# A change to a kernel

A Trainium2 kernel in raw Bass. Each change is traced through the code before it is run; then its result is given, and at the end why.

## The inputs

From the reference program:

~~~python
D_MODEL = 1024
BATCH = 1
SEQ = 512
DEPTH = 1
CONV_CH = D_MODEL
CONV_WIDTH = 31
HEAD_DIM = 64
N_Q_HEADS = D_MODEL // HEAD_DIM
N_KV_HEADS = N_Q_HEADS // 8
GROUP = N_Q_HEADS // N_KV_HEADS
WINDOW = 128
ROT_DIM = HEAD_DIM // 4
ROPE_THETA = 500000.0
W_CONV_COLS = 2 * CONV_CH
W_Q_COLS = N_Q_HEADS * HEAD_DIM
W_KV_COLS = N_KV_HEADS * HEAD_DIM
W_GATE_COLS = 2 * D_MODEL
IN_COLS = W_CONV_COLS + W_Q_COLS + 2 * W_KV_COLS + W_GATE_COLS
N_EXPERTS = 32
TOP_K = 4
D_EXPERT = D_MODEL
SWIGLU_LIMIT = 7.0
SWIGLU_ALPHA = 1.702
EXPERT_BLOCK = 128
RMS_EPS = 1e-5
LN_EPS = 1e-5
kernel_name = "hybrid_conformer_swa_sink_moe_block"
F32 = jnp.float32
_drawn_inputs = setup_inputs
def setup_inputs(seed: int = 0) -> dict:
    key = jax.random.key(seed)
    ks = jax.random.split(key, 20)
    L, D, C, E, F = DEPTH, D_MODEL, CONV_CH, N_EXPERTS, D_EXPERT
    nrm = lambda k, shape, fan: jax.random.normal(k, shape, F32) * (fan ** -0.5)
    x = jax.random.normal(ks[0], (BATCH, SEQ, D), F32)
    positions = jnp.broadcast_to(jnp.arange(SEQ, dtype=jnp.int32), (BATCH, SEQ))
    return {
        "x": x,
        "positions": positions,
        "g_mix_norm": 1.0 + 0.02 * jax.random.normal(ks[1], (L, D), F32),
        "w_in": nrm(ks[2], (L, D, IN_COLS), D),
        "w_dw": nrm(ks[3], (L, CONV_WIDTH, C), CONV_WIDTH),
        "b_dw": 0.01 * jax.random.normal(ks[4], (L, C), F32),
        "g_conv_ln": 1.0 + 0.02 * jax.random.normal(ks[5], (L, C), F32),
        "b_conv_ln": 0.01 * jax.random.normal(ks[6], (L, C), F32),
        "w_conv_out": nrm(ks[7], (L, C, D), C),
        "attn_sinks": 0.5 * jax.random.normal(ks[8], (L, N_Q_HEADS), F32),
        "w_attn_out": nrm(ks[9], (L, N_Q_HEADS * HEAD_DIM, D), N_Q_HEADS * HEAD_DIM),
        "w_out": nrm(ks[10], (L, D, D), D),
        "g_ffn_norm": 1.0 + 0.02 * jax.random.normal(ks[11], (L, D), F32),
        "w_router": nrm(ks[12], (L, D, E), D),
        "b_router": 0.01 * jax.random.normal(ks[13], (L, E), F32),
        "w_mlp1": nrm(ks[14], (L, E, D, 2 * F), D),
        "b_mlp1": 0.01 * jax.random.normal(ks[15], (L, E, 2 * F), F32),
        "w_mlp2": nrm(ks[16], (L, E, F, D), F),
        "b_mlp2": 0.01 * jax.random.normal(ks[17], (L, E, D), F32),
        "g_final": 1.0 + 0.02 * jax.random.normal(ks[18], (D,), F32),
    }
def setup_inputs(seed=0):
    import zlib
    import numpy as np
    out = dict(_drawn_inputs(seed))
    spreads = {}
    factors = {'b_conv_ln': 2.803, 'attn_sinks': 5.901, 'b_mlp1': 8.0, 'b_mlp2': 8.0, 'g_final': 2.906}
    for name, (base, spread) in spreads.items():
        noise = np.random.default_rng([zlib.crc32(name.encode()), seed]).standard_normal(out[name].shape)
        drawn = base * np.exp(spread * noise) if base else spread * noise
        out[name] = __import__('jax').numpy.asarray(drawn.astype(out[name].dtype))
    for name, factor in factors.items():
        out[name] = (out[name] * factor).astype(out[name].dtype)
    return out
~~~

## The kernel

This version passes the check below. Parts that the changes do not touch are left out, as marked.

~~~python
from contextlib import ExitStack
import numpy as np
import concourse.bass as bass
from concourse import mybir
F32 = mybir.dt.float32
BF16 = mybir.dt.bfloat16
I32 = mybir.dt.int32
ALU = mybir.AluOpType
ACT = mybir.ActivationFunctionType
AX = mybir.AxisListType
P = 128
D = 1024
SEQ = 512
TT = SEQ // P
KB = D // P
TAPS = 31
HALO = TAPS - 1
CW = SEQ + HALO
HEADS = 16
KV = 2
HD = 64
WIN = 128
SCALE = HD ** -0.5
EPS = 1e-5
E = 32
TOPK = 4
CAP = 96
G = 32
NG = CAP // G
FC = 256
LIMIT = 7.0
ALPHA = 1.702
MORE = (SEQ * TOPK) // CAP
NSLOT = 4
NU = 16
C_CONV, C_Q, C_KV, C_GATE, C_COUT, C_AOUT, C_WOUT, N_CHUNK = 0, 16, 24, 28, 44, 52, 60, 68
SKIP = 27
def used(n):
    return n + 1 if isinstance(n, int) and n < SKIP else n
def loads(n):
    return n // NSLOT + 1 - (n > SKIP and n % NSLOT == SKIP % NSLOT)
K_ID, K_MEAN, K_ONE, K_ROT, K_MASK = 0, 128, 256, 384, 512
K_FREQ = K_MASK + 512
K_HALFPI = K_FREQ + 1
K_PAD = K_HALFPI + 1
K_ROW = K_PAD + NG
K_P = K_ROW + NG
K_W = K_P + 1
B_TRI, B_ONE, B_SLOT = 0, 128, 256
HOT = NG * P + CAP
B_TOK = B_SLOT + HOT
B_W = B_TOK + TT * 3
V_DW, V_BDW, V_GLN, V_BLN, V_GMIX, V_BR = 0, 248, 256, 264, 272, 280
V_W = 281
TWO_PI = 2.0 * np.pi
PI_A = 6.28125
PI_B = float(np.floor((TWO_PI - PI_A) * 2**20) / 2**20)
PI_C = float(TWO_PI - PI_A - PI_B)
ROUND = 1.5 * 2.0**23
MASKED = -1e30
UNROUTED = 4096.0
class Tensors:
    pass
class Chain:
    def __init__(self, eng, sem):
        self.eng, self.sem, self.n = eng, sem, 0
    def add(self, ins):
        ins.then_inc(self.sem, 1)
        self.n += 1
    def sync(self, back=0, base=0):
        self.eng.wait_ge(self.sem, base + self.n - back)
    def link(self, ins, base=0):
        self.add(ins)
        self.sync(0, base)
def at(ap3, i):
    return ap3[:, bass.ds(i, 1), :].rearrange("p a n -> p (a n)")
def halves(ap, n):
    return ap.rearrange("p (a n) -> p a n", n=n)
def dense_half(nc, t):
    bank = t.bank
    ident = t.kf[:, K_ID:K_ID + P]
    eps = t.eps[:, 0:1]
    with nc.Block() as block:
        @block.sync
        def _(sp):
            sp.dma_start(t.kf[:, :], t.d_kf).then_inc(t.s_const, 16)
            for q in range(4):
                sp.dma_start(t.xT[:, 2 * q:2 * q + 2, :], t.d_xT[:, 2 * q:2 * q + 2, :]).then_inc(t.s_xT[q], 16)
            for s in range(NSLOT):
                sp.dma_start(t.wring[:, s, :], t.d_dense[s]).then_inc(t.s_w[s], 16)
            with sp.Fori(1, C_KV // NSLOT) as r:
                for s in range(NSLOT):
                    sp.wait_ge(t.s_prod, (r - 1) * NSLOT + s + 1)
                    sp.dma_start(t.wring[:, s, :], t.d_dense[bass.ds(r * NSLOT + s, 1)].rearrange("a p n -> (a p) n")).then_inc(t.s_w[s], 16)
            for n in range(C_KV, C_GATE + NSLOT):
                if n != SKIP:
                    if n - NSLOT != SKIP:
                        sp.wait_ge(t.s_prod, used(n - NSLOT))
                    sp.dma_start(t.wring[:, n % NSLOT, :], t.d_dense[n]).then_inc(t.s_w[n % NSLOT], 16)
            with sp.Fori(C_GATE // NSLOT + 1, N_CHUNK // NSLOT) as r:
                for s in range(NSLOT):
                    sp.wait_ge(t.s_prod, (r - 1) * NSLOT + s)
                    sp.dma_start(t.wring[:, s, :], t.d_dense[bass.ds(r * NSLOT + s, 1)].rearrange("a p n -> (a p) n")).then_inc(t.s_w[s], 16)
            sp.wait_ge(t.s_stat, 3)
            sp.wait_ge(t.s_ln, KB)
            sp.dma_start(t.h[:, :, :], t.d_x.rearrange("(a p) d -> p a d", p=P)).then_inc(t.s_x, 16)
            sp.wait_ge(t.s_merge, 2 * KB)
            for k in range(KB):
                sp.dma_start(t.w1[:, k, :], t.d_w1[0, k * P:(k + 1) * P, :]).then_inc(t.s_w1[k], 16)
            for j in range(4):
                sp.dma_start(t.w2[:, j, :, :], t.d_w2[0, j * FC:(j + 1) * FC, :].rearrange("(a p) n -> p a n", p=P)).then_inc(t.s_w2[j], 16)
            for j in range(TT):
                sp.wait_ge(t.s_u2, j + 1)
                sp.dma_start(t.d_u2[j * P:(j + 1) * P, :], t.u2[:, j, :]).then_inc(t.s_u2out, 16)
            sp.wait_ge(t.s_list, 1)
            sp.dma_start(t.d_list, t.listcol[:, :]).then_inc(t.s_listout, 16)
            sp.wait_ge(t.s_listout, 16)
            sp.dma_start(t.lists[:, :], t.d_list.rearrange("p c -> (p c)").unsqueeze(0)).then_inc(t.s_listin, 16)
            for j in range(TT):
                sp.wait_ge(t.s_acc, 2 * j + 2)
                sp.dma_start(t.d_acc[j * P:(j + 1) * P, :], t.h[:, j, :]).then_inc(t.s_accout, 16)
            sp.wait_ge(t.s_listin, 16)
            sp.wait_ge(t.s_u2out, 16 * TT)
            sp.wait_ge(t.s_accout, 16 * TT)
        @block.gpsimd
        def _(pool):
            pool.memset(t.cT[:, :, 0:HALO], 0.0).then_inc(t.s_zero, 1)
            pool.memset(t.kT[:, :, 0:WIN], 0.0).then_inc(t.s_zero, 1)
            pool.memset(t.v[:, 0, :], 0.0).then_inc(t.s_zero, 1)
            pool.wait_ge(t.s_rope, 2)
            pool.memset(t.zrow[:, :], 0.0).then_inc(t.s_zero, 1)
            pool.wait_ge(t.s_zero, 4)
            pool.dma_start(t.d_acc[SEQ:SEQ + P, :], t.zrow[:, :]).then_inc(t.s_scat, 48)
        @block.scalar
        def _(act):
# ... lines 136 to 150 left out
            with act.Fori(0, C_Q // NSLOT) as r:
                for s in range(2):
                    act.wait_ge(t.s_prod, r * 4 + s * 2 + 1)
                    act.activation(t.cT[:, bass.ds(r * 2 + s, 1), HALO:CW].rearrange("p a n -> p (a n)"), bank[2 * s][:, :], ACT.Copy).then_inc(t.s_evac, 1)
                    act.wait_ge(t.s_prod, r * 4 + s * 2 + 2)
                    act.activation(at(t.gates, r * 2 + s + KB), bank[2 * s + 1][:, :], ACT.Sigmoid).then_inc(t.s_evac, 1)
# ... lines 157 to 210 left out
        def _(pe):
            def product(out, s, rhs):
                for k in range(KB):
                    mm = pe.matmul(out, t.wring[:, s, k * P:(k + 1) * P], rhs[:, k, :], start=(k == 0), stop=(k == KB - 1))
                mm.then_inc(t.s_prod, 1)
# ... lines 216 to 240 left out
            for n in range(C_GATE, C_COUT):
                s = n % NSLOT
                pe.wait_ge(t.s_w[s], 16 * loads(n))
                pe.wait_ge(t.s_evac, n - 3 if n < C_GATE + 3 else n - NSLOT)
                product(bank[s][:, :], s, t.uT)
                i = n - C_GATE
# ... lines 247 to 359 left out
        def _(dve):
# ... lines 361 to 371 left out
            step.link(dve.tensor_scalar(t.ang[:, :], t.ang[:, :], 3.1415925, -3.1415925, ALU.min, ALU.max))
            dve.tensor_scalar(t.cos[:, :], t.ang[:, :], -1.0, None, ALU.mult).then_inc(t.s_ang, 1)
            dve.wait_ge(t.s_ang, 1)
            dve.tensor_tensor(t.cos[:, :], t.cos[:, :], t.ang[:, :], ALU.max).then_inc(t.s_ang, 1)
            dve.wait_ge(t.s_root, 1)
            step.link(dve.reciprocal(t.rstd[:, :], t.rstd[:, :]))
# ... lines 378 to 385 left out
                def tap(k):
                    return t.cT[:, bass.ds(i, 1), k:k + SEQ].rearrange("p a n -> p (a n)")
                def weight(k):
                    return t.chan[:, bass.ds(i * TAPS + V_DW + k, 1)]
# ... lines 390 to 412 left out
            for k in range(KB):
                dve.tensor_tensor(t.cv[:, k, :], t.cv[:, k, :], bank[6][:, :], ALU.subtract).then_inc(t.s_cent, 1)
            dve.wait_ge(t.s_cent, KB)
            dve.wait_ge(t.s_root, 2)
# ... lines 417 to 466 left out
            for j in range(TT):
                for c in range(2):
                    dve.tensor_tensor(t.h[:, j, c * SEQ:(c + 1) * SEQ], t.h[:, j, c * SEQ:(c + 1) * SEQ], bank[2 * j + c][:, :], ALU.add).then_inc(t.s_h, 1)
            dve.wait_ge(t.s_h, 2 * TT)
            dve.wait_ge(t.s_late, 32)
# ... lines 472 to 478 left out
            dve.wait_ge(t.s_route, 1)
            dve.tensor_scalar(t.lT[:, :], bank[4][:, 0:P], t.chan[:, V_BR:V_BR + 1], None, ALU.add).then_inc(t.s_lt, 1)
            dve.wait_ge(t.s_route, 2)
            step.link(dve.tensor_copy(t.logits[:, :, :], halves(bank[5][:, 0:P], E)))
            for j in range(TT):
                step.add(dve.max(t.top[:, j, :], t.logits[:, j, :]))
            step.sync()
            dve.tensor_scalar(t.nv1[:, :].unsqueeze(2), t.top[:, :, 0:1], -1.0, None, ALU.mult).then_inc(t.s_top, 1)
            v4 = t.top[:, :, TOPK - 1:TOPK].to_broadcast([P, TT, E])
            step.add(dve.tensor_tensor(t.sel[:, :, :], t.logits[:, :, :], v4, ALU.is_gt))
            step.link(dve.tensor_tensor(t.tie[:, :, :], t.logits[:, :, :], v4, ALU.is_equal))
            step.link(dve.tensor_reduce(t.room[:, :], t.sel[:, :, :], AX.X, ALU.add))
            step.link(dve.tensor_scalar(t.room[:, :], t.room[:, :], -1.0, float(TOPK), ALU.mult, ALU.add))
            for j in range(TT):
                step.add(dve.tensor_tensor_scan(t.rank[:, j, :], t.kf[:, K_ONE:K_ONE + E], t.tie[:, j, :], 0.0, ALU.mult, ALU.add))
# ... lines 494 to 499 left out
            step.link(dve.tensor_tensor(t.gate[:, :, :], t.gexp[:, :, :], t.sel[:, :, :], ALU.mult))
            step.link(dve.tensor_reduce(t.room[:, :], t.gate[:, :, :], AX.X, ALU.add))
            step.link(dve.reciprocal(t.room[:, :], t.room[:, :]))
            dve.tensor_tensor(t.gate[:, :, :], t.gate[:, :, :], t.room[:, :].unsqueeze(2).to_broadcast([P, TT, E]), ALU.mult).then_inc(t.s_gate, 1)
            dve.wait_ge(t.s_route, 4)
            step.link(dve.tensor_scalar(t.tie[:, :, :], t.sel[:, :, :], -UNROUTED, UNROUTED, ALU.mult, ALU.add))
            step.add(dve.tensor_tensor(t.place[:, :, :], halves(bank[6][:, 0:TT * E], E), t.tie[:, :, :], ALU.add))
            step.link(dve.tensor_copy(t.cnt[:, :], bank[7][:, 0:E]))
            step.link(dve.tensor_scalar(t.more[:, :], t.cnt[:, :], float(CAP), None, ALU.is_gt))
            for m in range(2, -(-SEQ // CAP)):
                step.link(dve.scalar_tensor_tensor(t.more[:, :], t.cnt[:, :], float(CAP * m), t.more[:, :], ALU.is_gt, ALU.add))
            step.link(dve.tensor_tensor_scan(t.run[:, :], t.kf[:, K_ONE:K_ONE + E], t.more[:, :], 0.0, ALU.mult, ALU.add))
            extra, own, before, isx = (t.tmp[:, c:c + 1] for c in range(4))
            pnum = t.kf[:, K_P:K_P + 1]
            step.link(dve.tensor_scalar(extra, pnum, float(E), None, ALU.subtract))
            step.add(dve.tensor_scalar(isx, pnum, float(E), None, ALU.is_ge))
            step.link(dve.tensor_scalar(t.below[:, :], t.run[:, :], extra, None, ALU.is_le))
            step.link(dve.tensor_reduce(own, t.below[:, :], AX.X, ALU.add))
            step.link(dve.tensor_tensor(t.below[:, :], t.below[:, :], t.more[:, :], ALU.mult))
            step.link(dve.tensor_reduce(before, t.below[:, :], AX.X, ALU.add))
            step.link(dve.tensor_scalar(own, own, float(E - 1), pnum, ALU.min, ALU.subtract))
            step.link(dve.tensor_tensor(own, own, isx, ALU.mult))
            step.add(dve.tensor_scalar(t.listcol[:, 0:1], own, pnum, None, ALU.add))
            step.link(dve.tensor_tensor(extra, extra, before, ALU.subtract))
            step.link(dve.tensor_scalar(extra, extra, 1.0, float(CAP), ALU.add, ALU.mult))
            step.link(dve.tensor_tensor(extra, extra, isx, ALU.mult))
            step.link(dve.tensor_scalar(t.listcol[:, 1:2], t.run[:, E - 1:E], float(E), None, ALU.add))
            dve.sem_inc(t.s_list, 1)
            dve.tensor_scalar(t.diag[:, :], ident, extra, None, ALU.mult).then_inc(t.s_diag, 1)
            for j in range(TT):
                step.add(dve.tensor_copy(t.bring[:, j, :, 0:3], t.kb[:, B_TOK + 3 * j:B_TOK + 3 * j + 3].unsqueeze(1).to_broadcast([P, E, 3])))
            dve.wait_ge(t.s_gate, 1)
            dve.wait_ge(t.s_route, 5)
            step.add(dve.tensor_copy(t.gT[:, :], bank[5][:, P:2 * P]))
            step.link(dve.tensor_copy(t.bring[:, :, :, 3], t.gate[:, :, :]))
            dve.sem_inc(t.s_gT, 1)
            step.link(dve.tensor_tensor(t.gate[:, :, :], t.gate[:, :, :], t.bring[:, :, :, 3], ALU.subtract))
            step.link(dve.tensor_copy(t.bring[:, :, :, 4], t.gate[:, :, :]))
            step.link(dve.tensor_tensor(t.gate[:, :, :], t.gate[:, :, :], t.bring[:, :, :, 4], ALU.subtract))
            step.link(dve.tensor_copy(t.bring[:, :, :, 5], t.gate[:, :, :]))
            for j in range(TT):
                for c in range(2):
                    dve.wait_ge(t.s_bias, 2 * j + c + 1)
                    dve.tensor_tensor(t.h[:, j, c * SEQ:(c + 1) * SEQ], t.h[:, j, c * SEQ:(c + 1) * SEQ], bank[2 * (j % 2) + c][:, :], ALU.add).then_inc(t.s_acc, 1)
            dve.wait_ge(t.s_first, 1)
            dve.tensor_copy(t.first[:, :], bank[4][:, 0:P]).then_inc(t.s_efirst, 1)
def mixture(nc, t):
    bank = t.bank
    ident = t.kf[:, K_ID:K_ID + P]
    PT, PX, PY = (5, 0, 1), (3, 4), (6, 7)
    with nc.Block() as block:
        def expert_of(eng, i):
            return eng.value_load(t.lists[0:1, bass.ds(i * 2, 1)], min_val=0, max_val=E - 1)
        def block_count(eng):
            return eng.value_load(t.lists[0:1, 1:2], min_val=E, max_val=E + MORE)
        @block.sync
        def _(sp):
            n = block_count(sp)
            with sp.Fori(0, n - 1) as i:
                e = expert_of(sp, i + 1)
                for k in range(KB):
                    sp.wait_ge(t.s_w1used, i * KB + k + 1)
                    sp.dma_start(t.w1[:, k, :], t.d_w1[bass.ds(e, 1), k * P:(k + 1) * P, :].rearrange("a p n -> (a p) n")).then_inc(t.s_w1[k], 16)
                for j in range(4):
                    sp.wait_ge(t.s_w2used, i * 4 + j + 1)
                    sp.dma_start(t.w2[:, j, :, :], t.d_w2[bass.ds(e, 1), j * FC:(j + 1) * FC, :].rearrange("e (a p) n -> p (e a) n", p=P)).then_inc(t.s_w2[j], 16)
        @block.gpsimd
        def _(pool):
            n = block_count(pool)
            def gather():
                pool.indirect_dma_start(out=t.xg[:, :], out_offset=None, in_=t.d_u2, in_offset=bass.IndirectOffsetOnAxis(ap=t.gidx[:, 0:1], axis=0)).then_inc(t.s_gather, 16)
            pool.wait_ge(t.s_gidx, 1)
            gather()
            with pool.Fori(0, n) as i:
                pool.wait_ge(t.s_gidx, i + 2)
                pool.wait_ge(t.s_xt, i * 2 + 2)
                pool.sem_inc(t.s_go, 1)
                gather()
                for g in range(NG):
                    pool.wait_ge(t.s_ysb, i * NG + g + 2)
                    pool.wait_ge(t.s_sidx, i + 1)
                    pool.sem_inc(t.s_go, 1)
                    pool.indirect_dma_start(out=t.d_acc4, out_offset=bass.IndirectOffsetOnAxis(ap=t.sidx[:, g:g + 1], axis=0), in_=t.ysb[:, g, :],
                                            in_offset=None, compute_op=ALU.add).then_inc(t.s_scat, 16)
            pool.wait_ge(t.s_gather, n * 16 + 16)
            pool.wait_ge(t.s_scat, n * 48 + 48)
        @block.scalar
        def _(act):
            n = block_count(act)
            def turn(i):
                act.wait_ge(t.s_xt, i * 2 + 1)
                act.activation(t.xe[:, 0:4, :], halves(bank[PX[0]][:, 0:4 * CAP], CAP), ACT.Copy).then_inc(t.s_xe, 1)
            act.dma_start(t.b1[:, :], t.d_b1[0]).then_inc(t.s_b1, 16)
            turn(0)
            with act.Fori(0, n) as i:
                for g in range(NG):
                    act.wait_ge(t.s_glu, i * NG + g + 1)
                    act.activation(t.sig[:, g, :], t.hb[:, g, 0:FC], ACT.Sigmoid, scale=ALPHA).then_inc(t.s_sig, 1)
                e = expert_of(act, i + 1)
                act.dma_start(t.b1[:, :], t.d_b1[bass.ds(e, 1)].rearrange("a p n -> (a p) n")).then_inc(t.s_b1, 16)
                turn(i + 1)
                act.wait_ge(t.s_scat, i * 48 + 48)
                for g in range(NG):
                    if g < NG - 1:
                        act.wait_ge(t.s_y, i * (NG - 1) + g + 1)
                    else:
                        act.wait_ge(t.s_w2used, i * 4 + 4)
                    act.activation(t.ysb[:, g, :], bank[PY[g % 2]][:, 0:FC], ACT.Copy, scale=t.sgate[:, bass.ds(i * NG + g, 1)]).then_inc(t.s_ysb, 1)
            act.wait_ge(t.s_b1, n * 16 + 16)
            act.sem_inc(t.s_go, 1)
        @block.tensor
        def _(pe):
            n = block_count(pe)
            def dispatch(i):
                e = expert_of(pe, i)
                pe.wait_ge(t.s_hot, i + 1)
                for g in range(NG):
                    for j in range(TT):
                        pe.matmul(bank[5][:, 8 * g:8 * g + 6], t.hot[:, j, g * P:(g + 1) * P], t.bring[:, j, bass.ds(e, 1), :].rearrange("p a n -> p (a n)"),
                                  start=(j == 0), stop=(j == TT - 1))
                for j in range(TT):
                    mm = pe.matmul(bank[5][0:CAP, 32:35], t.hot[:, j, NG * P:], t.bring[:, j, bass.ds(e, 1), 0:3].rearrange("p a n -> p (a n)"),
                                   start=(j == 0), stop=(j == TT - 1), tile_position=(0, 0))
                mm.then_inc(t.s_disp, 1)
            def turn(i):
                pe.wait_ge(t.s_gather, i * 16 + 16)
                for c in range(2):
                    for x in range(4):
                        k = 4 * c + x
                        mm = pe.transpose(bank[PX[c]][:, x * CAP:(x + 1) * CAP], t.xg[:, k * P:(k + 1) * P], ident[0:CAP, 0:CAP])
                    mm.then_inc(t.s_xt, 1)
            def up(k, g):
                for c in range(4):
                    cols = t.w1[:, k, :].rearrange("p (a n) -> p a n", a=2)[:, :, c * FC:(c + 1) * FC]
                    mm = pe.matmul(halves(bank[g][c * G:(c + 1) * G, :], FC), t.xe[:, k, g * G:(g + 1) * G], cols,
                                   start=(k == 0), stop=(k == KB - 1), tile_position=(0, c * G))
                return mm
            def turn_act(i, g):
                pe.wait_ge(t.s_a, i * NG + g + 1)
                for x in range(2):
                    mm = pe.transpose(bank[PT[g]][:, x * P:(x + 1) * P], t.a[:, g, x * P:(x + 1) * P], ident)
                mm.then_inc(t.s_at, 1)
            def down(i, g):
                pe.wait_ge(t.s_ae, i * NG + g + 1)
                pe.wait_ge(t.s_ysb, i * NG + (2 if g == 2 else 1))
                for b in range(4):
                    if g == 0:
                        pe.wait_ge(t.s_w2[b], i * 16 + 16)
                    for x in range(2):
                        for c in range(4):
                            mm = pe.matmul(bank[PY[g % 2]][c * G:(c + 1) * G, 0:FC], t.aT[:, g, x, b * G:(b + 1) * G], t.w2[:, b, x, c * FC:(c + 1) * FC],
                                           start=(b == 0 and x == 0), stop=(b == 3 and x == 1), tile_position=(0, c * G))
                    if g == NG - 1:
                        mm.then_inc(t.s_w2used, 1)
                if g < NG - 1:
                    mm.then_inc(t.s_y, 1)
            dispatch(0)
            turn(0)
            with pe.Fori(0, n) as i:
                pe.wait_ge(t.s_xe, i * 2 + 2)
                pe.wait_ge(t.s_hfree, i * NG + NG)
                for k in range(4):
                    pe.wait_ge(t.s_w1[k], i * 16 + 16)
                    for g in range(NG):
                        mm = up(k, g)
                    mm.then_inc(t.s_w1used, 1)
                    if k == 0:
                        pe.wait_ge(t.s_slots, i + 1)
                        dispatch(i + 1)
                for g in range(NG):
                    for k in range(4, KB):
                        if g == 0:
                            pe.wait_ge(t.s_w1[k], i * 16 + 16)
                        mm = up(k, g)
                        if g == NG - 1:
                            mm.then_inc(t.s_w1used, 1)
                    if g < NG - 1:
                        mm.then_inc(t.s_up, 1)
                pe.wait_ge(t.s_slots, i + 2)
                turn_act(i, 0)
                turn(i + 1)
                turn_act(i, 1)
                down(i, 0)
                turn_act(i, 2)
                down(i, 1)
                down(i, 2)
        @block.vector
        def _(dve):
            n = block_count(dve)
            dve.sem_inc(t.s_hfree, NG)
            dve.sem_inc(t.s_ysb, 1)
            def find(i, chain, base):
                e = expert_of(dve, i)
                for j in range(TT):
                    ins = dve.tensor_scalar(t.hot[:, j, :], t.kb[:, B_SLOT:B_SLOT + HOT], t.first[:, bass.ds(i, 1)],
                                            t.place[:, j, bass.ds(e, 1)], ALU.add, ALU.is_equal)
                    if j < TT - 1:
                        chain.add(ins)
                chain.sync(0, base)
                ins.then_inc(t.s_hot, 1)
            def slots(i, chain, base):
                dve.wait_ge(t.s_disp, i + 1)
                chain.add(dve.tensor_copy(t.slot[:, :, :], bank[5][:, 0:24].rearrange("p (a n) -> p a n", n=8)[:, :, 0:6]))
                dve.tensor_copy(t.rowf[:, 0:2], bank[5][0:CAP, 32:34]).then_inc(t.s_slots, 1)
                chain.sync(0, base)
                dve.wait_ge(t.s_slots, i + 2)
                q, r, one = (t.slot[:, :, c] for c in range(3))
                chain.add(dve.tensor_tensor(t.rowf[:, 2:3], t.rowf[:, 0:1], t.rowf[:, 1:2], ALU.add))
                chain.add(dve.tensor_tensor(q, q, r, ALU.add))
                chain.link(dve.tensor_tensor(one, one, t.kf[:, K_PAD:K_PAD + NG], ALU.mult), base)
                dve.tensor_scalar(t.gidx[:, :], t.rowf[:, 2:3], 0.25, None, ALU.mult).then_inc(t.s_gidx, 1)
                chain.add(dve.tensor_tensor(q, q, t.kf[:, K_ROW:K_ROW + NG], ALU.add))
                chain.link(dve.tensor_tensor(t.slot[:, :, 3], t.slot[:, :, 3], t.slot[:, :, 4], ALU.add), base)
                chain.link(dve.tensor_tensor(t.srow[:, bass.ds(i * NG, NG)], q, one, ALU.add), base)
                chain.link(dve.tensor_tensor(t.sgate[:, bass.ds(i * NG, NG)], t.slot[:, :, 3], t.slot[:, :, 5], ALU.add), base)
            def turn(i):
                dve.wait_ge(t.s_xt, i * 2 + 2)
                dve.tensor_copy(t.xe[:, 4:8, :], halves(bank[PX[1]][:, 0:4 * CAP], CAP)).then_inc(t.s_xe, 1)
            def gated(i, g, chain, base):
                if g < NG - 1:
                    dve.wait_ge(t.s_up, i * (NG - 1) + g + 1)
                else:
                    dve.wait_ge(t.s_w1used, i * KB + KB)
                if g == 0:
                    dve.wait_ge(t.s_b1, i * 16 + 16)
                dve.tensor_tensor(t.hb[:, g, :], bank[g][:, :], t.b1[:, :], ALU.add).then_inc(t.s_hfree, 1)
                dve.wait_ge(t.s_hfree, i * NG + g + 1 + NG)
                dve.tensor_scalar(t.hb[:, g, 0:FC], t.hb[:, g, 0:FC], LIMIT, None, ALU.min).then_inc(t.s_glu, 1)
                chain.link(dve.tensor_scalar(t.hb[:, g, FC:], t.hb[:, g, FC:], LIMIT, -LIMIT, ALU.min, ALU.max), base)
                dve.wait_ge(t.s_glu, i * NG + g + 1)
                chain.link(dve.scalar_tensor_tensor(t.a[:, g, :], t.hb[:, g, FC:], 1.0, t.hb[:, g, 0:FC], ALU.add, ALU.mult), base)
            def swiglu(i, g):
                dve.wait_ge(t.s_sig, i * NG + g + 1)
                dve.tensor_tensor(t.a[:, g, :], t.a[:, g, :], t.sig[:, g, :], ALU.mult).then_inc(t.s_a, 1)
            def turned(i, g):
                dve.wait_ge(t.s_at, i * NG + g + 1)
                dve.tensor_copy(t.aT[:, g, :, :], halves(bank[PT[g]][:, 0:2 * P], P)).then_inc(t.s_ae, 1)
            pre = Chain(dve, t.s_pre)
            dve.sem_inc(t.s_slots, 1)
            find(0, pre, 0)
            slots(0, pre, 0)
            turn(0)
            STEPS = 3 + 8 + 2 * NG
            with dve.Fori(0, n) as i:
# ... lines 744 to 746 left out
                dve.wait_ge(t.s_scat, i * 48 + 48)
                dve.tensor_copy(t.sidx[:, :], t.srow[:, bass.ds(i * NG, NG)]).then_inc(t.s_sidx, 1)
                for g in range(2):
                    gated(i, g, step, base)
# ... lines 751 to 761 left out
        def _(sp):
            sp.dma_start(t.gfin[:, :], t.d_gfin.partition_broadcast(P)).then_inc(t.s_fin, 16)
            for j in range(TT):
                sp.dma_start(t.h[:, j, :], t.d_acc[j * P:(j + 1) * P, :]).then_inc(t.s_hin[j], 16)
            for j in range(TT):
                sp.wait_ge(t.s_res, j + 1)
                sp.dma_start(t.out[j * P:(j + 1) * P, :], t.u2[:, j, :]).then_inc(t.s_out, 16)
            sp.wait_ge(t.s_out, 16 * TT)
        @block.scalar
        def _(act):
            for j in range(TT):
                act.wait_ge(t.s_hin[j], 16)
                act.activation(t.u2[:, j, :], t.h[:, j, :], ACT.Square, accum_out=t.ss[:, j:j + 1]).then_inc(t.s_fss, 1)
                act.wait_ge(t.s_fss, j + 1)
                act.activation(t.ss[:, j:j + 1], t.ss[:, j:j + 1], ACT.Sqrt, bias=t.eps[:, 0:1], scale=1.0 / D).then_inc(t.s_froot, 1)
        @block.vector
        def _(dve):
            dve.wait_ge(t.s_fin, 16)
            for j in range(TT):
                dve.wait_ge(t.s_froot, j + 1)
                dve.reciprocal(t.ss[:, j:j + 1], t.ss[:, j:j + 1]).then_inc(t.s_frec, 1)
                dve.wait_ge(t.s_frec, j + 1)
                dve.scalar_tensor_tensor(t.u2[:, j, :], t.h[:, j, :], t.ss[:, j:j + 1], t.gfin[:, :], ALU.mult, ALU.mult).then_inc(t.s_res, 1)
def build(nc, io):
    with ExitStack() as ctx:
# ... lines 787 to 794 left out
        t.d_sinks = io["d_sinks"]
        t.d_wr = io["d_wr"]
        t.d_gffn = io["d_gffn"]
        t.d_gfin = io["d_gfin"]
        t.d_b2 = io["d_b2"]
        t.d_b1 = io["d_b1"]
        t.d_w1 = io["d_w1"]
        t.d_w2 = io["d_w2"]
        t.out = io["out"]
        def sb(name, shape, dt=F32):
            return ctx.enter_context(nc.sbuf_tensor(name, shape, dt))
        def sem(name):
            return ctx.enter_context(nc.semaphore(name))
        def sems(name, n):
            return [sem(f"{name}_{i}") for i in range(n)]
        t.d_acc = nc.dram_tensor("acc", (SEQ + P, D), F32, kind="Internal").ap()
        t.d_acc4 = t.d_acc.rearrange("r (c n) -> (r c) n", n=FC)
        t.d_u2 = nc.dram_tensor("u2_rows", (SEQ, D), F32, kind="Internal").ap()
        t.d_list = nc.dram_tensor("block_list", (P, 2), I32, kind="Internal").ap()
        big = sb("big", [P, 24576])
        t.w1 = big[:, 0:16384].rearrange("p (k n) -> p k n", k=KB)
        t.w2 = big[:, 16384:24576].rearrange("p (j a n) -> p j a n", j=4, a=2)
        t.qT = halves(big[:, 0:4096], SEQ)
        t.gates = halves(big[:, 4096:12288], SEQ)
        t.cT = halves(big[:, 12288:12288 + KB * CW], CW)
        t.cv = halves(big[:, 16640:20736], SEQ)
        t.kT = halves(big[:, 20736:22016], SEQ + WIN)
        t.v = halves(big[:, 22016:22656], P)
        xT = sb("xT", [P, 4096])
        t.xT = t.oT = halves(xT[:, :], SEQ)
        t.u2 = halves(xT[:, :], D)
        uT = sb("uT", [P, 4096])
        t.uT = halves(uT[:, :], SEQ)
        t.h = halves(uT[:, :], D)
        ring = sb("ring", [P, 4096])
        t.wring = halves(ring[:, :], D)
        t.xg = ring[0:CAP, 0:1024]
# ... lines 832 to 834 left out
        t.gfin = ring[:, 0:1024]
        mix = sb("mix", [P, 4096])
        t.mix = t.u2T = halves(mix[:, :], SEQ)
        t.a = halves(mix[:, 0:768], FC)
        t.aT = mix[:, 768:1536].rearrange("p (g x n) -> p g x n", g=NG, x=2)
        t.ysb = halves(mix[:, 1536:2304], FC)
        t.hot = halves(mix[:, 2304:2304 + TT * HOT // 2].bitcast(BF16), HOT)
        sm = sb("sm", [P, 2048])
        t.sm = sm[:, :].rearrange("p (u x n) -> p u x n", u=2, x=4)
        t.gffn, t.b2, t.kb32 = sm[:, 0:1024], sm[:, 1024:2048], sm[:, 0:B_W]
        t.pT = sb("pT", [P, 2, 4, P])
        rope = sb("rope", [P, 1024])
        t.sin, t.cos, t.junk = rope[:, 0:512], rope[:, 512:1024], rope[:, :]
        angles = sb("angles", [P, 1024])
        t.ang, t.pos_i, t.zrow = angles[:, 0:512], angles[:, 512:1024].bitcast(I32), angles[:, :]
        t.rstd, t.odd, t.b1 = (sb(x, [P, 512]) for x in ("rstd", "odd", "b1"))
        t.kf, t.kb, t.chan = sb("kf", [P, K_W]), sb("kb", [P, B_W], BF16), sb("chan", [P, V_W])
        t.sinks, t.wr, t.eps = sb("sinks_sb", [P, HEADS]), sb("wr", [P, KB * E]), sb("eps", [P, 1])
        t.negm, t.rsum, t.esink, t.mx = (sb(x, [P, NU, 4]) for x in ("negm", "rsum", "esink", "mx"))
        t.ss, t.nv1, t.room = (sb(x, [P, TT]) for x in ("ss", "nv1", "room"))
        t.lT, t.gT, t.diag, t.first = (sb(x, [P, P]) for x in ("lT", "gT", "diag", "first"))
        t.logits, t.sel, t.tie, t.rank, t.gexp, t.gate, t.place = (
            sb(x, [P, TT, E]) for x in ("logits", "sel", "tie", "rank", "gexp", "gate", "place"))
        t.selb, t.top = sb("selb", [P, TT, E], BF16), sb("top", [P, TT, 8])
        t.cnt, t.more, t.run, t.below = (sb(x, [P, E]) for x in ("cnt", "more", "run", "below"))
        t.tmp, t.listcol, t.lists = sb("tmp", [P, 4]), sb("listcol", [P, 2], I32), sb("lists", [1, 2 * P], I32)
        t.bring = sb("bring", [P, TT, E, 6], BF16)
        t.slot, t.rowf, t.gidx, t.sidx = sb("slot", [P, NG, 6]), sb("rowf", [CAP, 3]), sb("gidx", [CAP, 1], I32), sb("sidx", [P, NG], I32)
        t.srow, t.sgate = sb("srow", [P, NG * 64]), sb("sgate", [P, NG * 64])
        t.bank = [ctx.enter_context(nc.psum_tensor(f"bank{i}", [P, 512], F32)) for i in range(8)]
        t.s_const = sem("s_const")
        t.s_sq = sem("s_sq")
        t.s_stat = sem("s_stat")
        t.s_eps = sem("s_eps")
        t.s_root = sem("s_root")
        t.s_ang = sem("s_ang")
        t.s_rope = sem("s_rope")
        t.s_prod = sem("s_prod")
        t.s_evac = sem("s_evac")
        t.s_gated = sem("s_gated")
        t.s_cent = sem("s_cent")
        t.s_lnt = sem("s_lnt")
        t.s_lns = sem("s_lns")
        t.s_ln = sem("s_ln")
# ... lines 879 to 922 left out
        t.s_w1used = sem("s_w1used")
        t.s_w2used = sem("s_w2used")
# ... lines 925 to 932 left out
        t.s_sig = sem("s_sig")
        t.s_y = sem("s_y")
        t.s_hot = sem("s_hot")
        t.s_disp = sem("s_disp")
        t.s_a = sem("s_a")
        t.s_at = sem("s_at")
        t.s_ae = sem("s_ae")
        t.s_hfree = sem("s_hfree")
        t.s_up = sem("s_up")
        t.s_slots = sem("s_slots")
        t.s_pre = sem("s_pre")
        t.s_step = sem("s_step")
# ... lines 945 to 952 left out
        t.s_w = sems("s_w", NSLOT)
        t.s_w1 = sems("s_w1", KB)
        t.s_w2 = sems("s_w2", 4)
        t.s_hin = sems("s_hin", TT)
# ... lines 957 to 959 left out
def constants():
    p = np.arange(P)
    kf = np.zeros((P, K_W), np.float32)
    kf[:, K_ID:K_ID + P] = np.eye(P)
    kf[:, K_MEAN:K_MEAN + P] = 1.0 / D
    kf[:, K_ONE:K_ONE + P] = 1.0
    rot = HD // 8
    for head in range(2):
        for d in range(rot):
            kf[head * HD + d + rot, K_ROT + head * HD + d] = -1.0
            kf[head * HD + d, K_ROT + head * HD + d + rot] = 1.0
            freq = np.float32(500000.0) ** np.float32(-2.0 * d / (2 * rot))
            kf[head * HD + d, K_FREQ] = kf[head * HD + d + rot, K_FREQ] = freq
    q, k = np.arange(WIN)[:, None] + WIN, np.arange(2 * WIN)[None, :]
    band = (q - k >= 0) & (q - k < WIN)
    kf[:, K_MASK:K_MASK + 256] = np.where(band, 0.0, MASKED)
    kf[:, K_MASK + 256:K_MASK + 512] = np.where(band & (k >= WIN), 0.0, MASKED)
    kf[:, K_HALFPI] = np.pi / 2
    tile, token = p // G, p % G
    for g in range(NG):
        pad = 4 * (SEQ + g * G + token)
        kf[:, K_PAD + g] = -pad
        kf[:, K_ROW + g] = pad + tile
    kf[:, K_P] = p
    kb = np.zeros((P, B_W), np.float32)
    kb[:, B_TRI:B_TRI + P] = p[:, None] < p[None, :]
    kb[:, B_ONE:B_ONE + P] = 1.0
    for g in range(NG):
        kb[:, B_SLOT + g * P:B_SLOT + (g + 1) * P] = g * G + token[None, :]
    kb[:, B_SLOT + NG * P:B_SLOT + HOT] = np.arange(CAP)
    for j in range(TT):
        kb[:, B_TOK + 3 * j:B_TOK + 3 * j + 3] = np.stack([np.full(P, 4 * P * j), 4 * p, np.ones(P)], 1)
    return kf, kb
def lay_out(a):
    def blocks(w):
        n = w.shape[1] // P
        return w.reshape(KB, P, n, P).transpose(2, 1, 0, 3).reshape(n, P, KB * P)
    def by_channel(v):
        return v.reshape(KB, P).T
    w_in = a["w_in"][0]
    conv_value, conv_gate, wq, wk, wv, gates = np.split(w_in, np.cumsum([D, D, D, KV * HD, KV * HD]), axis=1)
    pairs = np.stack([blocks(conv_value), blocks(conv_gate)], 1).reshape(16, P, D)
    twice = np.concatenate([wk[:, 0:HD], wk[:, 0:HD], wk[:, HD:], wk[:, HD:]], 1)
    dense = np.concatenate([
        pairs, blocks(wq), blocks(twice), blocks(wv), np.zeros((1, P, D), np.float32), blocks(gates),
        blocks(a["w_conv_out"][0]), blocks(a["w_attn_out"][0]), a["w_out"][0].reshape(KB, P, D)])
    kf, kb = constants()
    w_dw = a["w_dw"][0].reshape(TAPS, KB, P).transpose(2, 1, 0).reshape(P, KB * TAPS)
    router_bias = np.tile(a["b_router"][0], TT).reshape(P, 1)
    chan = np.concatenate([w_dw] + [by_channel(a[x][0]) for x in ("b_dw", "g_conv_ln", "b_conv_ln", "g_mix_norm")] + [router_bias], 1)
    sinks = a["attn_sinks"][0].reshape(4, 2, 2).transpose(0, 2, 1).reshape(HEADS)
    b1 = a["b_mlp1"][0].reshape(E, 2, 4, FC).transpose(0, 2, 1, 3).reshape(E, 4, 1, 2 * FC)
    return {
        "d_kf": kf, "d_kb": kb, "d_dense": dense, "d_chan": chan,
        "d_x": a["x"][0], "d_xT": a["x"][0].T.reshape(KB, P, SEQ).transpose(1, 0, 2),
        "d_pos": a["positions"].astype(np.int32).reshape(SEQ), "d_sinks": sinks,
        "d_wr": a["w_router"][0].reshape(KB, P, E).transpose(1, 0, 2).reshape(P, KB * E),
        "d_gffn": a["g_ffn_norm"][0], "d_gfin": a["g_final"],
        "d_b2": np.tile(a["b_mlp2"][0], (TT, 1)), "d_b1": np.broadcast_to(b1, (E, 4, G, 2 * FC)).reshape(E, P, 2 * FC),
        "d_w1": a["w_mlp1"][0], "d_w2": a["w_mlp2"][0],
    }
def kernel(**inputs):
    import concourse.bacc as bacc
    from concourse.bass_utils import run_bass_kernel_spmd as run
    arrays = {k: np.ascontiguousarray(v) for k, v in lay_out({k: np.asarray(v) for k, v in inputs.items()}).items()}
    nc = bacc.Bacc("TRN2", target_bir_lowering=False, num_devices=1)
    io = {name: nc.dram_tensor(f"in_{name}", x.shape, mybir.dt.from_np(x.dtype), kind="ExternalInput").ap() for name, x in arrays.items()}
    io["out"] = nc.dram_tensor("out_rows", (SEQ, D), F32, kind="ExternalOutput").ap()
    build(nc, io)
    r = run(nc, [{f"in_{k}": v for k, v in arrays.items()}], core_ids=[0])
    return r.results[0]["out_rows"].reshape(1, SEQ, D)
~~~

## The check

Each version is built for the chip and then run in the instruction-level simulator with its race detector on. The run must end, and the outputs must be finite and agree with the reference within bounds. A version can fail by a data race, a semaphore race, a deadlock, NaN or inf, wrong values, a read of memory that it has not written, or a refusal by the build. The simulator fills memory that was never written with NaN and refuses most reads of bytes that still belong to an earlier tile. The race detector takes semaphore waits and drains, with what follows from them, as order. Queue order serves between TensorE's matmuls and transposes, except in the row-tile case below; on another engine it does not order a compute instruction's write after an earlier compute instruction's read, whatever the distance. It also counts as data races, when nothing orders them, two engines on one PSUM bank and 32-partition quadrant, reads included; two matmuls from different row tiles of one tiling mode into one bank and quadrant; and two Pool instructions in which different Q7 cores both read or both write the same 16 partitions, the cores being counted from each operand's start partition. A wait on an engine's compute instruction covers its earlier compute instructions. Most reads of SBUF or PSUM bytes last written under another tensor's name are refused, padding included.

## Change 1, to the kernel above

~~~diff
--- before.py
+++ after.py
@@ -32,6 +32,7 @@
 ALPHA = 1.702
 MORE = (SEQ * TOPK) // CAP
 NSLOT = 4
+LIST = 3
 NU = 16
 C_CONV, C_Q, C_KV, C_GATE, C_COUT, C_AOUT, C_WOUT, N_CHUNK = 0, 16, 24, 28, 44, 52, 60, 68
 SKIP = 27
@@ -45,7 +46,8 @@
 K_PAD = K_HALFPI + 1
 K_ROW = K_PAD + NG
 K_P = K_ROW + NG
-K_W = K_P + 1
+K_E = K_P + 1
+K_W = K_E + E
 B_TRI, B_ONE, B_SLOT = 0, 128, 256
 HOT = NG * P + CAP
 B_TOK = B_SLOT + HOT
@@ -523,7 +525,13 @@
             step.link(dve.tensor_tensor(extra, extra, before, ALU.subtract))
             step.link(dve.tensor_scalar(extra, extra, 1.0, float(CAP), ALU.add, ALU.mult))
             step.link(dve.tensor_tensor(extra, extra, isx, ALU.mult))
-            step.link(dve.tensor_scalar(t.listcol[:, 1:2], t.run[:, E - 1:E], float(E), None, ALU.add))
+            step.add(dve.tensor_scalar(t.listcol[:, 1:2], t.run[:, E - 1:E], float(E), None, ALU.add))
+            step.link(dve.tensor_scalar(own, own, pnum, None, ALU.add))
+            step.link(dve.tensor_scalar(t.below[:, :], t.kf[:, K_E:K_E + E], own, None, ALU.is_equal))
+            step.link(dve.tensor_tensor(t.below[:, :], t.below[:, :], t.cnt[:, :], ALU.mult))
+            step.link(dve.tensor_reduce(own, t.below[:, :], AX.X, ALU.add))
+            step.link(dve.tensor_tensor(own, own, extra, ALU.subtract))
+            step.link(dve.tensor_scalar(t.listcol[:, 2:3], own, 0.0, None, ALU.max))
             dve.sem_inc(t.s_list, 1)
             dve.tensor_scalar(t.diag[:, :], ident, extra, None, ALU.mult).then_inc(t.s_diag, 1)
             for j in range(TT):
@@ -549,7 +557,7 @@
     PT, PX, PY = (5, 0, 1), (3, 4), (6, 7)
     with nc.Block() as block:
         def expert_of(eng, i):
-            return eng.value_load(t.lists[0:1, bass.ds(i * 2, 1)], min_val=0, max_val=E - 1)
+            return eng.value_load(t.lists[0:1, bass.ds(i * LIST, 1)], min_val=0, max_val=E - 1)
         def block_count(eng):
             return eng.value_load(t.lists[0:1, 1:2], min_val=E, max_val=E + MORE)
         @block.sync
@@ -639,8 +647,8 @@
                 for x in range(2):
                     mm = pe.transpose(bank[PT[g]][:, x * P:(x + 1) * P], t.a[:, g, x * P:(x + 1) * P], ident)
                 mm.then_inc(t.s_at, 1)
-            def down(i, g):
-                pe.wait_ge(t.s_ae, i * NG + g + 1)
+            def down(i, g, last):
+                pe.wait_ge(t.s_ae, i * NG + g + 2)
                 pe.wait_ge(t.s_ysb, i * NG + (2 if g == 2 else 1))
                 for b in range(4):
                     if g == 0:
@@ -649,45 +657,63 @@
                         for c in range(4):
                             mm = pe.matmul(bank[PY[g % 2]][c * G:(c + 1) * G, 0:FC], t.aT[:, g, x, b * G:(b + 1) * G], t.w2[:, b, x, c * FC:(c + 1) * FC],
                                            start=(b == 0 and x == 0), stop=(b == 3 and x == 1), tile_position=(0, c * G))
-                    if g == NG - 1:
+                    if g == last:
                         mm.then_inc(t.s_w2used, 1)
-                if g < NG - 1:
+                if g < last:
                     mm.then_inc(t.s_y, 1)
+            def work(i, groups):
+                last = groups - 1
+                for k in range(4):
+                    pe.wait_ge(t.s_w1[k], i * 16 + 16)
+                    for g in range(groups):
+                        mm = up(k, g)
+                    mm.then_inc(t.s_w1used, 1)
+                    if k == 0:
+                        pe.wait_ge(t.s_slots, i + 1)
+                        dispatch(i + 1)
+                for g in range(groups):
+                    for k in range(4, KB):
+                        if g == 0:
+                            pe.wait_ge(t.s_w1[k], i * 16 + 16)
+                        mm = up(k, g)
+                        if g == last:
+                            mm.then_inc(t.s_w1used, 1)
+                    if g < last:
+                        mm.then_inc(t.s_up, 1)
+                if groups < NG:
+                    pe.wait_ge(t.s_w1used, i * KB + KB)
+                    pe.sem_inc(t.s_up, 1)
+                    pe.sem_inc(t.s_at, 1)
+                pe.wait_ge(t.s_slots, i + 2)
+                turn_act(i, 0)
+                turn(i + 1)
+                turn_act(i, 1)
+                down(i, 0, last)
+                if groups == NG:
+                    turn_act(i, 2)
+                down(i, 1, last)
+                if groups == NG:
+                    down(i, 2, last)
+                else:
+                    pe.wait_ge(t.s_w2used, i * 4 + 4)
+                    pe.sem_inc(t.s_y, 1)
             dispatch(0)
             turn(0)
             with pe.Fori(0, n) as i:
                 pe.wait_ge(t.s_xe, i * 2 + 2)
                 pe.wait_ge(t.s_hfree, i * NG + NG)
-                for k in range(4):
-                    pe.wait_ge(t.s_w1[k], i * 16 + 16)
-                    for g in range(NG):
-                        mm = up(k, g)
-                    mm.then_inc(t.s_w1used, 1)
-                    if k == 0:
-                        pe.wait_ge(t.s_slots, i + 1)
-                        dispatch(i + 1)
-                for g in range(NG):
-                    for k in range(4, KB):
-                        if g == 0:
-                            pe.wait_ge(t.s_w1[k], i * 16 + 16)
-                        mm = up(k, g)
-                        if g == NG - 1:
-                            mm.then_inc(t.s_w1used, 1)
-                    if g < NG - 1:
-                        mm.then_inc(t.s_up, 1)
-                pe.wait_ge(t.s_slots, i + 2)
-                turn_act(i, 0)
-                turn(i + 1)
-                turn_act(i, 1)
-                down(i, 0)
-                turn_act(i, 2)
-                down(i, 1)
-                down(i, 2)
+                pe.wait_ge(t.s_ae, i * NG + 1)
+                tokens = pe.value_load(t.lists[0:1, bass.ds(i * LIST + 2, 1)], min_val=0, max_val=SEQ)
+                with pe.If(tokens > (NG - 1) * G):
+                    work(i, NG)
+                with pe.Else():
+                    work(i, NG - 1)
         @block.vector
         def _(dve):
             n = block_count(dve)
             dve.sem_inc(t.s_hfree, NG)
             dve.sem_inc(t.s_ysb, 1)
+            dve.sem_inc(t.s_ae, 1)
             def find(i, chain, base):
                 e = expert_of(dve, i)
                 for j in range(TT):
@@ -810,7 +836,7 @@
         t.d_acc = nc.dram_tensor("acc", (SEQ + P, D), F32, kind="Internal").ap()
         t.d_acc4 = t.d_acc.rearrange("r (c n) -> (r c) n", n=FC)
         t.d_u2 = nc.dram_tensor("u2_rows", (SEQ, D), F32, kind="Internal").ap()
-        t.d_list = nc.dram_tensor("block_list", (P, 2), I32, kind="Internal").ap()
+        t.d_list = nc.dram_tensor("block_list", (P, LIST), I32, kind="Internal").ap()
         big = sb("big", [P, 24576])
         t.w1 = big[:, 0:16384].rearrange("p (k n) -> p k n", k=KB)
         t.w2 = big[:, 16384:24576].rearrange("p (j a n) -> p j a n", j=4, a=2)
@@ -857,7 +883,7 @@
             sb(x, [P, TT, E]) for x in ("logits", "sel", "tie", "rank", "gexp", "gate", "place"))
         t.selb, t.top = sb("selb", [P, TT, E], BF16), sb("top", [P, TT, 8])
         t.cnt, t.more, t.run, t.below = (sb(x, [P, E]) for x in ("cnt", "more", "run", "below"))
-        t.tmp, t.listcol, t.lists = sb("tmp", [P, 4]), sb("listcol", [P, 2], I32), sb("lists", [1, 2 * P], I32)
+        t.tmp, t.listcol, t.lists = sb("tmp", [P, 4]), sb("listcol", [P, LIST], I32), sb("lists", [1, LIST * P], I32)
         t.bring = sb("bring", [P, TT, E, 6], BF16)
         t.slot, t.rowf, t.gidx, t.sidx = sb("slot", [P, NG, 6]), sb("rowf", [CAP, 3]), sb("gidx", [CAP, 1], I32), sb("sidx", [P, NG], I32)
         t.srow, t.sgate = sb("srow", [P, NG * 64]), sb("sgate", [P, NG * 64])
@@ -981,6 +1007,7 @@
         kf[:, K_PAD + g] = -pad
         kf[:, K_ROW + g] = pad + tile
     kf[:, K_P] = p
+    kf[:, K_E:K_E + E] = np.arange(E)
     kb = np.zeros((P, B_W), np.float32)
     kb[:, B_TRI:B_TRI + P] = p[:, None] < p[None, :]
     kb[:, B_ONE:B_ONE + P] = 1.0
~~~

### Trace

1. The diff, hunk by hunk.
 - Constants: `LIST = 3`; `K_E = K_P + 1`, `K_W = K_E + E`. `kf` grows by 32 columns.
 - Routing: `listcol[:, 1:2]` changes from link to add; six instructions on `own` and `below` compute a token count into `listcol[:, 2:3]`.
 - `expert_of` uses stride `LIST`.
 - `down(i, g, last)`: waits `s_ae` one higher; `s_w2used` and `s_y` follow `last`.
 - `work(i, groups)`: the former loop body, plus for two groups a wait on `s_w1used`, `sem_inc` of `s_up` and `s_at`, later a wait on `s_w2used` and `sem_inc` of `s_y`.
 - PE loop: new wait on `s_ae`, a `value_load` of the count, If/Else.
 - Vector: `dve.sem_inc(t.s_ae, 1)`.
 - `d_list`, `listcol`, `lists` widen to 3 columns; `constants` fills `K_E` with 0..31.

2. Space. The printed SBUF tensors, counted in fp32 columns per partition, come to 52,532 before (big 24,576; xT, uT, ring and mix 16,384; sm, pT, rope and angles 5,120; the small ones 6,452). That is 210,128 bytes. Growth is 32 + 1 + 128 columns, 644 bytes, giving 210,772. The Trainium skill's SBUF page states about 208 KiB usable. There are about 2,000 bytes spare before allocation padding, so this closes on the printed tensors, though narrowly.

3. Is the token count right? Before the hunk `own` is zero for rows p < 32 and expert − p for extra rows. Adding `pnum` yields the expert. `is_equal` against `K_E` picks one entry, multiplication by `cnt` and the reduction give its count, and `extra` (start slot of the block) is subtracted. For p < 32 `extra` is 0 through `isx`. Max with 0 keeps the load's range [0, 512]. The result is the tokens at or after the block's start, so `> 64` means group 2 is needed. Each dependent operation is linked, and the first link also covers the earlier `step.add` reading `own`. `dve.sem_inc(t.s_list, 1)` follows the last link. Closed.

4. List transfer. `d_list` (128, 3) flattens to 384 elements, `lists` is `[1, 384]`, and loads at 3i, 3i + 2 and 1 agree. Writers and readers use the same names. Closed.

5. How often does Else run? 512 · 4 / 32 gives 64 tokens per expert on average, so blocks of at most 64 tokens must exist: were all 32 experts above 64, the total would be at least 2,080, more than 2,048. Else is certain to be taken.

6. Stale data in Else. `gated(i, 2)` reads `bank[2]`, holding an earlier block's result or the dense part's bias sum; both were written under that name. Were `turned(i, 2)` and the ScalarE copy for g = 2 to run, they read bank 1 (group 1's up result) and bank 6 (group 0's down result). Empty slots match no token, so `hot` is zero, the gate sum is zero and rows go to the pads. Finite stale data times zero closes the value question.

7. Counts of `s_up`, `s_y`, `s_w1used`, `s_w2used` in Else. `s_up`: the g = 0 matmul gives 2i + 1, then the wait `s_w1used >= 8i + 8` and `sem_inc` give 2i + 2. `gated(i, 1)` waits for 2i + 2, which follows all up matmuls. `s_y`: `down(i, 0)` gives 2i + 1; the wait `s_w2used >= 4i + 4` precedes the second. `s_w2used` rises by 4, in `down(i, 1)`. These are in order and complete.

8. `s_ae`: seed 1 plus three `turned` per trip. `down(i, g)` waiting for 3i + g + 2 is the former wait shifted by the seed. The loop-top wait 3i + 1 requires all earlier `turned`; it keeps the next `up` into bank 1 behind `turned(i − 1, 2)`. At i = 0 the seed meets it. No deadlock appears: the previous trip supplied three `s_at` increments.

9. `s_at` in Else: does each wait still mean its own transpose? The increments are, in program order, `pe.sem_inc(t.s_at, 1)`, `turn_act(i, 0)`, `turn_act(i, 1)`. At i = 0 the values are: bare increment 1, transposes of group 0 into bank 5 give 2, transposes of group 1 into bank 0 give 3. The readers are `dve.wait_ge(t.s_at, i * NG + g + 1)`: `turned(0, 0)` waits for 1, `turned(0, 1)` for 2, `turned(0, 2)` for 3. Each is met one increment early, for the two groups that have transposes in Else. At a middle trip i = 10 they wait for 31, 32, 33; 31 is the bare increment and 32 comes from group 0. The same offset holds at the last trip.

10. Does anything else order them? The vector loop's tail, where `turned` is called, is left out. The count in `down` and the bank rotation require g in ascending order. For group 0, `turn(i + 1)` placed before `turned(i, 0)` could help, because its wait on `s_xt` follows `turn_act(i, 0)` on PE.

11. For group 1 that does not help: PE issues `turn(i + 1)` before `turn_act(i, 1)`, so `s_xt` does not cover the transposes into bank 0. After `turn_act(i, 1)` PE signals only `s_at` (value 3i + 3), then `s_y` and `s_w2used`, on which ScalarE and Sync wait in the printed lines. `swiglu` waits on `s_sig`, whose ScalarE instruction precedes those waits. Nor can `turned(i, 1)` sit behind a wait on the third `s_at`: that belongs to `turned(i, 2)`, which follows it.

12. The consequence: `dve.tensor_copy(t.aT[:, g, :, :], ...)` for g = 1 may read bank 0 while PE writes `bank[PT[1]]`, the same bank and all quadrants. The Trainium skill's PSUM page says a TensorE write and a VectorE read on one bank and quadrant collide, and the hardware does not arbitrate. Stale contents there would also give wrong values downstream.

13. Is it a semaphore race first? The bare increment follows the loop-top wait, which covers all earlier `s_at` consumers, and the transposes complete in PE program order. The increments are ordered among themselves; the waits are merely off by one. That closes it.

14. Weighing: the count, list and idle-group values hold. The early `s_at` increment breaks the order between transpose and copy in every Else block, on every schedule in the sense that no wait covers it. Wrong values are its consequence; the unordered PSUM access is met first. The forecast is a data race on bank 0 (and possibly bank 5), with some reserve for the omitted vector tail.

Verdict before the run: it fails with a data race (chance of passing: 5 in 100).

### Result

The version failed with a data race.

~~~text
PsumBankConflict: PSUM bank conflict (core 0): DVE READ(bank5) and the earlier PE WRITE(bank5) both use PSUM bank 5, partitions 0-31, and nothing orders them: the earlier instruction is PE instruction #1264 and engine DVE is only synchronized with PE instructions through #1262.
Prior Instruction I-3966 :  PE Matmult out=[dt.float32@bank5_set+128:[[512, 128], [1, 128]]] in=[dt.float32@kf_set:[[1065, 128], [1, 128]], dt.float32@mix_set+128:[[4096, 128], [1, 128]]] start_tensor_calc=True stop_tensor_calc=True is_transpose=True tile_size=(128, 128) tile_position=(0, 0)  update:S[s_at]++1
Current Instruction I-4288 : DVE TensorCopy wait:S[s_at]>=R[DVE_tmp_4257] out=[dt.float32@mix_set+768:[[4096, 128], [1, 256]]] in=[dt.float32@bank5_set:[[512, 128], [1, 256]]]  update:S[s_ae]++1
~~~

## Trying a fix

Step 9 found this: `pe.sem_inc(t.s_at, 1)` stands before both transposes. #1264 is the second transpose of `turn_act(i, 0)` into bank 5; `turned(i, 0)` reads there, synchronized only through #1262. The bare increment must instead come third, after a wait for the first two.

~~~diff
--- before.py
+++ after.py
@@ -684,5 +684,4 @@
                     pe.wait_ge(t.s_w1used, i * KB + KB)
                     pe.sem_inc(t.s_up, 1)
-                    pe.sem_inc(t.s_at, 1)
                 pe.wait_ge(t.s_slots, i + 2)
                 turn_act(i, 0)
@@ -692,4 +691,7 @@
                 if groups == NG:
                     turn_act(i, 2)
+                else:
+                    pe.wait_ge(t.s_at, i * NG + 2)
+                    pe.sem_inc(t.s_at, 1)
                 down(i, 1, last)
                 if groups == NG:
~~~

In Else, groups 0 and 1 now supply `s_at` 3i + 1 and 3i + 2 themselves, and the bare increment follows both by the added wait, so each copy waits for its own transposes. The trip still adds three. The wait needs only PE's own transposes, so it adds no cycle. The `s_up` and `s_y` increments already have such waits. Remaining risk lies in the left-out vector tail and in Else paths that the first fault hid. Chance of passing: 87 in 100.

The patched version passed the check.

The passing run confirms that the patched `s_at` order meets the check; it was not run on a chip. The patch cures the fault and keeps both branches. The added wait comes before `down(i, 1, last)`, which needs group 1's copy, and so its transposes, anyway. The try guessed at no left-out line.

## Why change 1 failed

A wait for a count says only how many increments have come, so the increments that meet it must include one that comes from the producer whose data the reader takes, or that is ordered after that producer. Before the change, each `s_at` increment rode on the last transpose of its group, and `i * NG + g + 1` named exactly that group. In Else the bare increment came first, so the wait of `turned(i, 0)` was met before group 0's transposes into bank 5.

The rule on bank and quadrant is both the checker's and the PSUM page's: such a collision raises an error and can return wrong data. A chip is exposed to that, or to copying old bank contents (not run).

The trace in hindsight. The right cause was reached. Step 9 decided it: "Each is met one increment early", with 31 as the bare increment at trip 10; both recount correctly for groups 0 and 1. The space sum of step 2 recounts to 52,532 columns and about 2,000 bytes spare.

Step 10 rested on the left-out vector tail when it allowed that `turn(i + 1)` "could help" group 0. The result settles that nothing did: the reported pair is on bank 5. Step 14 put bank 0 first and bank 5 only as possible; the run stopped at bank 5, and the bank 0 pair was not run in isolation. The patched version keeps the count, list, space and idle-group parts and passes, consistent with steps 2 to 8.

To carry over. When a branch skips a producer and makes up its semaphore increment by hand, number the increments in the order in which they can arrive and see that each consumer's threshold is reached only after its own producer. A bare increment does not wait for earlier engine instructions to complete, so where it has to follow them it needs a wait that covers them or an explicit drain ahead of it. A correct total per trip does not show that a placeholder stands in the skipped producer's place.
